# A change to a kernel

A Trainium2 kernel in Tile for eight cores. Each change is traced through the code before it is run; then its result is given, and at the end why.

## The inputs

From the reference program:

~~~python
D_MODEL = 1024
BATCH = 1
SEQ = 512
DEPTH = 2
CHUNK = 64
HEAD_DIM = 64
ROPE_THETA = 10000.0
EPS = 1e-6
A_Q_HEADS = (D_MODEL // 2) // HEAD_DIM
A_KV_HEADS = A_Q_HEADS // 4
A_WINDOW = 128
A_PREV_CHUNKS = A_WINDOW // CHUNK
B_KEY_DIM = 128
B_VAL_DIM = 128
B_HEADS = (D_MODEL // 2) // B_VAL_DIM
B_BLOCK = 32
C_HEADS = D_MODEL // HEAD_DIM
C_PREV_CHUNKS = 8
REL_CLIP = 128
D_FF = 2816
CONV_WIDTH = 3
A_Q_DIM = A_Q_HEADS * HEAD_DIM
A_KV_DIM = A_KV_HEADS * HEAD_DIM
B_QK_DIM = B_HEADS * B_KEY_DIM
B_V_DIM = B_HEADS * B_VAL_DIM
EVEN_IN = A_Q_DIM + 2 * A_KV_DIM + 2 * B_QK_DIM + 2 * B_V_DIM
EVEN_MIX = A_Q_DIM + B_V_DIM
EVEN_SPLITS = (A_Q_DIM,
               A_Q_DIM + A_KV_DIM,
               A_Q_DIM + 2 * A_KV_DIM,
               A_Q_DIM + 2 * A_KV_DIM + B_QK_DIM,
               A_Q_DIM + 2 * A_KV_DIM + 2 * B_QK_DIM,
               A_Q_DIM + 2 * A_KV_DIM + 2 * B_QK_DIM + B_V_DIM)
C_DIM = C_HEADS * HEAD_DIM
ODD_IN = 3 * C_DIM
def setup_float32(seed: int = 0) -> dict:
    key = jax.random.key(0)
    ks = jax.random.split(key, 16)
    nrm = jax.random.normal
    x = nrm(ks[0], (BATCH, SEQ, D_MODEL), F32)
    even_w_in = nrm(ks[1], (N_EVEN, D_MODEL, EVEN_IN), F32) * D_MODEL ** -0.5
    even_w_out = nrm(ks[2], (N_EVEN, EVEN_MIX, D_MODEL), F32) * EVEN_MIX ** -0.5
    even_sinks = nrm(ks[3], (N_EVEN, A_Q_HEADS), F32) * 0.5
    hgrn_lb_logits = nrm(ks[4], (N_EVEN + 1, B_QK_DIM), F32) * 0.1
    hgrn_norm_w = 1.0 + 0.02 * nrm(ks[5], (N_EVEN, B_V_DIM), F32)
    odd_w_in = nrm(ks[6], (N_ODD, D_MODEL, ODD_IN), F32) * D_MODEL ** -0.5
    odd_w_out = nrm(ks[7], (N_ODD, C_DIM, D_MODEL), F32) * C_DIM ** -0.5
    odd_rel_bias = nrm(ks[8], (N_ODD, C_HEADS, 2 * REL_CLIP + 1), F32) * 0.1
    ffn_w_up = nrm(ks[9], (DEPTH, D_MODEL, 2 * D_FF), F32) * D_MODEL ** -0.5
    ffn_conv_w = nrm(ks[10], (DEPTH, CONV_WIDTH, D_FF), F32) * CONV_WIDTH ** -0.5
    ffn_conv_b = nrm(ks[11], (DEPTH, D_FF), F32) * 0.02
    ffn_w_down = nrm(ks[12], (DEPTH, D_FF, D_MODEL), F32) * D_FF ** -0.5
    norm_w = 1.0 + 0.02 * nrm(ks[13], (DEPTH, 4, D_MODEL), F32)
    return {"x": x, "even_w_in": even_w_in, "even_w_out": even_w_out, "even_sinks": even_sinks,
            "hgrn_lb_logits": hgrn_lb_logits, "hgrn_norm_w": hgrn_norm_w,
            "odd_w_in": odd_w_in, "odd_w_out": odd_w_out, "odd_rel_bias": odd_rel_bias,
            "ffn_w_up": ffn_w_up, "ffn_conv_w": ffn_conv_w, "ffn_conv_b": ffn_conv_b,
            "ffn_w_down": ffn_w_down, "norm_w": norm_w}
def setup_float32(seed=0):
    import zlib
    import numpy as np
    out = dict(_drawn_inputs(seed))
    spreads = {}
    factors = {'even_sinks': 8.0, 'hgrn_norm_w': 2.834, 'ffn_conv_b': 3.406}
    for name, (base, spread) in spreads.items():
        noise = np.random.default_rng([zlib.crc32(name.encode()), seed]).standard_normal(out[name].shape)
        drawn = base * np.exp(spread * noise) if base else spread * noise
        out[name] = __import__('jax').numpy.asarray(drawn.astype(out[name].dtype))
    for name, factor in factors.items():
        out[name] = (out[name] * factor).astype(out[name].dtype)
    return out
def setup_inputs():
    return {k: jnp.asarray(v).astype(jnp.bfloat16) for k, v in setup_float32(0).items()}
~~~

## The kernel

This version passes the check below.

~~~python
import numpy as np
import ml_dtypes
import concourse.bass as bass
from concourse import mybir
BF = mybir.dt.bfloat16
F32 = mybir.dt.float32
ACTF = mybir.ActivationFunctionType
ALU = mybir.AluOpType
AX = mybir.AxisListType
GROUPS = [list(range(8))]
EPS = 1e-6
S = 512
NH = 2
T = S // NH
NT = T // 128
FT = ((0, 128), (128, 128), (256, 96))
MASKED = -1e30
def input_shard_spec():
    r8 = ("core_a", "core_b", "hbm")
    return {
        "even_w_out": (None, None, r8),
        "odd_w_out": (None, None, r8),
        "ffn_w_down": (None, None, r8),
    }
def _const_table():
    ident = np.eye(128)
    rot = np.zeros((128, 128))
    for base in (0, 64):
        for d in range(32):
            rot[base + d + 32, base + d] = -1.0
            rot[base + d, base + d + 32] = 1.0
    maskT = np.zeros((128, 128))
    for m in range(128):
        for l in range(128):
            if m // 32 == l // 32 and m <= l:
                maskT[m, l] = 1.0
    amask = np.zeros((128, 256))
    amask[0:64, 0:64] = MASKED
    amask[64:128, 192:256] = MASKED
    inv = 10000.0 ** (-np.arange(0, 64, 2, dtype=np.float64) / 64)
    ang = np.arange(S)[None, :] * inv[:, None]
    cos = np.tile(np.cos(ang), (4, 1))
    sin = np.tile(np.sin(ang), (4, 1))
    return np.concatenate([ident, rot, maskT, amask, ident[::-1], cos, sin], axis=1).astype(ml_dtypes.bfloat16)
def kernel(tc, ins, outs):
    nc = tc.nc
    x = ins["x"][0]
    out = outs[0][0]
    ewi = ins["even_w_in"][0]
    ewo = ins["even_w_out"][0]
    owi = ins["odd_w_in"][0]
    owo = ins["odd_w_out"][0]
    wup = ins["ffn_w_up"]
    wdn = ins["ffn_w_down"]
    nw = ins["norm_w"]
    consts_d = nc.inline_tensor(_const_table(), name="consts_tab")
    identf_d = nc.inline_tensor(np.eye(128, dtype=np.float32), name="identf_tab")
    ext_d = nc.dram_tensor("relext", [2, 384], BF)
    from contextlib import ExitStack
    with ExitStack() as es:
        W = es.enter_context(tc.sbuf_pool(name="wts", bufs=1))
        P1 = es.enter_context(tc.sbuf_pool(name="act1", bufs=1))
        P2 = es.enter_context(tc.sbuf_pool(name="act2", bufs=2))
        PS = es.enter_context(tc.psum_pool(name="acc", bufs=4))
        PT = es.enter_context(tc.psum_pool(name="tps", bufs=2))
        def acc():
            return PS.tile([128, 512], F32, tag="acc", name="acc")
        def small():
            return PT.tile([128, 512], F32, tag="small", name="small")
        def smallb(shape):
            return PT.tile(shape, BF, tag="tpb", name="tpb")
        xin = P1.tile([128, 4, 1024], BF, name="xin")
        cst = W.tile([128, 1792], BF, name="cst")
        rows = P1.tile([128, 128], BF, name="rows")
        warm = W.tile([128, 512], BF, name="warm")
        nc.vector.memset(warm[:], 0.0)
        nc.vector.memset(rows[:], 0.0)
        we = W.tile([128, 8, 640], BF, name="we")
        def load_x(t, eng):
            eng.dma_start(out=xin[:, t, :], in_=x[t * 128:(t + 1) * 128, :])
        def load_we(c0, n, src):
            nc.sync.dma_start(out=we[:, :, c0:c0 + n], in_=ewi[:, bass.ds(src, n)].rearrange("(k p) c -> p k c", p=128))
        load_x(0, nc.sync)
        load_x(1, nc.scalar)
        nc.scalar.dma_start(out=cst[:, 0:768], in_=consts_d[:, 0:768])
        nc.scalar.preload_act_table(ACTF.Tanh)
        pid = nc.sync.partition_id()
        b2 = pid // 2
        load_we(0, 128, b2 * 128 + 1280)
        load_x(2, nc.sync)
        load_x(3, nc.sync)
        nc.sync.dma_start(out=rows[0:8, :], in_=nw[0, 0, :].rearrange("(k p) -> k p", p=128))
        nc.sync.dma_start(out=rows[8:16, :], in_=nw.rearrange("l n d -> (l n) d")[:, bass.ds(pid * 128, 128)])
        nc.sync.dma_start(out=rows[16:18, :], in_=ins["hgrn_lb_logits"][:, bass.ds(b2 * 128, 128)])
        nc.sync.dma_start(out=rows[18:19, 0:64], in_=ins["hgrn_norm_w"][:, bass.ds(pid * 64, 64)])
        load_we(384, 64, pid * 64 + 2304)
        load_we(128, 128, b2 * 128 + 768)
        load_we(256, 64, pid * 64)
        load_we(320, 64, (pid // 4) * 64 + 512)
        load_we(448, 64, pid * 64 + 1792)
        load_we(512, 64, b2 * 256 - pid * 64 + 1856)
        load_we(576, 64, (pid // 4) * 64 + 640)
        nc.sync.dma_start(out=cst[:, 768:1792], in_=consts_d[:, 768:1792])
        sink1 = P1.tile([1, 1], BF, name="sink1")
        nc.sync.dma_start(out=sink1[:], in_=ins["even_sinks"][:, bass.ds(pid, 1)])
        xown = P1.tile([128, 4, 128], BF, name="xown")
        nc.sync.dma_start(out=xown[:], in_=x[:, bass.ds(pid * 128, 128)].rearrange("(t p) c -> p t c", p=128))
        weo = W.tile([128, 8, 128], BF, name="weo")
        nc.sync.dma_start(out=weo[0:64], in_=ewo[512:1024, :].rearrange("(r p) c -> p r c", p=64))
        nc.sync.dma_start(out=weo[64:128], in_=ewo[0:512, :].rearrange("(r p) c -> p r c", p=64))
        rows2 = P1.tile([128, 128], BF, name="rows2")
        nc.gpsimd.memset(rows2[:], 0.0)
        cw = ins["ffn_conv_w"].rearrange("l t f -> (l t) f")
        cb = ins["ffn_conv_b"]
        for j, (o, n) in enumerate(FT):
            nc.sync.dma_start(out=rows2[8 * j:6 + 8 * j, 0:n], in_=cw[:, bass.ds(pid * 352 + o, n)])
            nc.sync.dma_start(out=rows2[6 + 8 * j:8 + 8 * j, 0:n], in_=cb[:, bass.ds(pid * 352 + o, n)])
        wl = P1.tile([1, 128], BF, name="wl")
        nc.sync.dma_start(out=wl[:], in_=nw[1, 3:4, bass.ds(pid * 128, 128)])
        identf = W.tile([128, 128], F32, name="identf")
        nc.sync.dma_start(out=identf[:], in_=identf_d[:, :])
        ident = cst[:, 0:128]
        rotm = cst[:, 128:256]
        maskT = cst[:, 256:384]
        amask = cst[:, 384:640]
        flip = cst[:, 640:768]
        cosT = cst[:, 768:1280]
        sinT = cst[:, 1280:1792]
        wu = [W.tile([128, 8, 704], BF, name=f"wu{l}") for l in range(2)]
        wd = [[W.tile([n, 8, 128], BF, name=f"wd{l}_{j}") for j, (o, n) in enumerate(FT)] for l in range(2)]
        wo = W.tile([128, 8, 384], BF, name="wo")
        woo = W.tile([128, 8, 128], BF, name="woo")
        def load_ffn(l):
            for v in range(2):
                for kk in range(2):
                    nc.sync.dma_start(
                        out=wu[l][:, kk * 4:kk * 4 + 4, v * 352:(v + 1) * 352],
                        in_=wup[l, kk * 512:(kk + 1) * 512, bass.ds(pid * 352 + v * 2816, 352)].rearrange("(k p) c -> p k c", p=128))
            for j, (o, n) in enumerate(FT):
                nc.sync.dma_start(out=wd[l][j][:], in_=wdn[l].rearrange("(r q) c -> q r c", q=352)[o:o + n])
        load_ffn(0)
        for i in range(3):
            nc.sync.dma_start(out=wo[:, :, i * 128:(i + 1) * 128],
                              in_=owi[:, bass.ds(pid * 128 + i * 1024, 128)].rearrange("(k p) c -> p k c", p=128))
        relr = P1.tile([2, 384], BF, name="relr")
        nc.sync.dma_start(out=relr[:, 0:256], in_=ins["odd_rel_bias"][0, bass.ds(pid * 2, 2), 1:257])
        nc.gpsimd.tensor_copy(relr[:, 256:384], relr[:, 255:256].to_broadcast([2, 128]))
        nc.sync.dma_start(out=ext_d[:, :], in_=relr[:])
        braw = P1.tile([128, 2, 256], BF, name="braw")
        bT = W.tile([128, 2, 256], BF, name="bT")
        for h in range(2):
            base = ext_d[h, 0:1]
            src = bass.AP(tensor=base.tensor, offset=base.offset, ap=[[1, 128], [1, 256]])
            nc.sync.dma_start(out=braw[:, h, :], in_=src)
        nc.sync.dma_start(out=woo[:], in_=owo.rearrange("(r p) c -> p r c", p=128))
        load_ffn(1)
        onesb = W.tile([128, 128], BF, name="onesb")
        nc.vector.memset(onesb[:], 1.0)
        ones_r = W.tile([128, 2], BF, name="ones_r")
        nc.vector.memset(ones_r[:, 0:1], 1.0 / 1024)
        nc.vector.memset(ones_r[:, 1:2], 2.0 / 1024)
        ones128 = W.tile([128, 64], BF, name="ones128")
        nc.vector.memset(ones128[:], 1.0 / 128)
        mhalf = W.tile([128, 8], F32, name="mhalf")
        nc.gpsimd.memset(mhalf[:], -0.5)
        epsc = W.tile([128, 1], F32, name="epsc")
        nc.gpsimd.memset(epsc[:], EPS)
        epsr = W.tile([128, NT, 4], F32, name="epsr")
        nc.gpsimd.memset(epsr[:], 0.0)
        nc.gpsimd.memset(epsr[:, :, 0:1], EPS / 8)
        nc.gpsimd.memset(epsr[:, :, 3:4], EPS / 8)
        scanm = W.tile([128, 256], BF, name="scanm")
        nc.gpsimd.memset(scanm[:], 1.0)
        nc.gpsimd.memset(scanm.rearrange("p (n l) -> p n l", l=32)[:, :, 0:1], 0.0)
        wps = acc()
        for _ in range(12):
            nc.tensor.matmul(wps[:], lhsT=warm[:, 0:128], rhs=warm[:], start=True, stop=True)
        xst = P1.tile([128, 8], F32, name="xst")
        xT = [P2.tile([128, 8, T], BF, name=f"xT{i}", tag=f"yg{i}", bufs=1) for i in range(NH)]
        sqs = P2.tile([128, 2, 1024], BF, name="sqs", tag="og81", bufs=1)
        rsd = P1.tile([128, 8], F32, name="rsd")
        xdg = [P1.tile([128, 128], BF, name=f"xdg{t}") for t in range(4)]
        def first_stats(t):
            sq = sqs[:, t % 2, :]
            if t % 2 == 0:
                nc.scalar.activation(sq, xin[:, t, :], ACTF.Square, scale=1.0 / 32, accum_out=xst[:, t:t + 1])
            else:
                nc.vector.scalar_tensor_tensor(out=sq, in0=xin[:, t, :], scalar=1.0 / 1024, in1=xin[:, t, :], op0=ALU.mult, op1=ALU.mult, accum_out=xst[:, t:t + 1])
            nc.vector.tensor_scalar(out=rsd[:, t:t + 1], in0=xst[:, t:t + 1], scalar1=EPS, scalar2=None, op0=ALU.add)
            nc.gpsimd.tensor_tensor(out=rsd[:, 4 + t:5 + t], in0=rsd[:, t:t + 1], in1=mhalf[:, 0:1], op=ALU.pow)
            nc.vector.tensor_scalar(out=xdg[t][:], in0=ident, scalar1=rsd[:, 4 + t:5 + t], scalar2=None, op0=ALU.mult)
        colf = W.tile([128, 64], F32, name="colf")
        nw0 = lambda k: colf[:, k:k + 1]
        nwc = lambda l, i: colf[:, 8 + 4 * l + i:9 + 4 * l + i]
        def first_transpose(i):
            for k in range(8):
                tp = acc()
                for t in range(NT):
                    tt = i * NT + t
                    nc.tensor.matmul(tp[:, t * 128:(t + 1) * 128], lhsT=xin[:, tt, k * 128:(k + 1) * 128], rhs=xdg[tt][:], start=True, stop=True)
                if k % 2 == 0:
                    nc.scalar.activation(xT[i][:, k, :], tp[:, 0:T], ACTF.Copy, scale=nw0(k))
                else:
                    nc.vector.tensor_scalar(out=xT[i][:, k, :], in0=tp[:, 0:T], scalar1=nw0(k), scalar2=None, op0=ALU.mult)
        first_stats(0)
        first_stats(1)
        tpc = smallb([128, 1024])
        nc.tensor.transpose(tpc[:, 0:128], rows[:], ident)
        nc.vector.tensor_copy(colf[:, 0:32], tpc[:, 0:32])
        first_transpose(0)
        first_stats(2)
        first_stats(3)
        lbt = P1.tile([128, 8], F32, name="lbt")
        nc.vector.tensor_tensor(out=lbt[:, 0:1], in0=colf[:, 16:17], in1=colf[:, 17:18], op=ALU.subtract)
        nc.scalar.activation(lbt[:, 1:2], lbt[:, 0:1], ACTF.Tanh, scale=0.5)
        nc.vector.tensor_scalar(out=lbt[:, 2:3], in0=lbt[:, 1:2], scalar1=0.25, scalar2=0.75, op0=ALU.mult, op1=ALU.add)
        nc.vector.tensor_scalar(out=lbt[:, 3:4], in0=lbt[:, 1:2], scalar1=-0.25, scalar2=0.25, op0=ALU.mult, op1=ALU.add)
        nc.vector.tensor_scalar(out=lbt[:, 4:5], in0=lbt[:, 3:4], scalar1=-1.0, scalar2=None, op0=ALU.mult)
        nc.vector.tensor_scalar(out=lbt[:, 5:6], in0=colf[:, 18:19], scalar1=0.5, scalar2=None, op0=ALU.mult)
        A_lb, B_lb, nB_lb, wgh = (lbt[:, i:i + 1] for i in (2, 3, 4, 5))
        def attn_tile(qT, kT, p0, qi, k_lo, bias, V, vcol, sink_ap, opsum, orow):
            kts = list(range(k_lo, qi + 1))
            nk = len(kts) * 128
            sp = acc()
            q_ap = qT[p0:p0 + 64, qi * 128:(qi + 1) * 128]
            nc.tensor.matmul(sp[:, 0:nk], lhsT=q_ap, rhs=kT[p0:p0 + 64, k_lo * 128:(qi + 1) * 128], start=True, stop=False)
            if qi > k_lo:
                nc.tensor.matmul(sp[:, nk - 256:nk - 128], lhsT=bias[:, 128:256], rhs=flip, start=False, stop=False)
            nc.tensor.matmul(sp[:, nk - 128:nk], lhsT=bias[:, 0:128], rhs=flip, start=False, stop=True)
            st = P2.tile([128, 8], F32, name="ast", tag="ast", bufs=4)
            nc.vector.reduce_max(out=st[:, 0:1], in_=sp[:, 0:nk], axis=AX.X, negate=True)
            nm = st[:, 0:1]
            if sink_ap is not None:
                nc.vector.tensor_scalar(out=st[:, 1:2], in0=st[:, 0:1], scalar1=sink_ap[:, 1:2], scalar2=None, op0=ALU.min)
                nm = st[:, 1:2]
            Pm = P2.tile([128, 512], BF, name="Pm", tag="Pm", bufs=3)
            nc.scalar.activation(Pm[:, 0:nk], sp[:, 0:nk], ACTF.Exp, bias=nm, accum_out=st[:, 2:3])
            den = st[:, 2:3]
            if sink_ap is not None:
                nc.scalar.activation(st[:, 3:4], sink_ap[:, 0:1], ACTF.Exp, bias=nm)
                nc.vector.tensor_tensor(out=st[:, 4:5], in0=st[:, 2:3], in1=st[:, 3:4], op=ALU.add)
                den = st[:, 4:5]
            nc.vector.reciprocal(out=st[:, 5:6], in_=den)
            Pn = P2.tile([128, 512], BF, name="Pn", tag="Pn", bufs=3)
            nc.vector.tensor_scalar(out=Pn[:, 0:nk], in0=Pm[:, 0:nk], scalar1=st[:, 5:6], scalar2=None, op0=ALU.mult)
            tp = smallb([128, 1024])
            for i in range(len(kts)):
                nc.tensor.transpose(tp[:, i * 128:(i + 1) * 128], Pn[:, i * 128:(i + 1) * 128], ident)
            PTs = P2.tile([128, 512], BF, name="PTs", tag="PTs", bufs=3)
            if qi % 2 == 0:
                nc.vector.tensor_copy(PTs[:, 0:nk], tp[:, 0:nk])
            else:
                nc.scalar.copy(PTs[:, 0:nk], tp[:, 0:nk])
            for i, kt in enumerate(kts):
                nc.tensor.matmul(opsum[orow:orow + 64, 0:128], lhsT=V[kt][:, vcol:vcol + 64], rhs=PTs[:, i * 128:(i + 1) * 128],
                                 start=(i == 0), stop=(i == len(kts) - 1))
        h = [P1.tile([128, T], F32, name=f"h_{i}") for i in range(NH)]
        hsq = [P1.tile([128, T], BF, name=f"hsq_{i}") for i in range(NH)]
        w2 = W.tile([128, 4, 2], BF, name="w2")
        def init_h():
            tph = smallb([128, 1024])
            for t in range(4):
                nc.tensor.transpose(tph[:, t * 128:(t + 1) * 128], xown[:, t, :], ident)
            for i in range(NH):
                nc.vector.tensor_copy(h[i][:], tph[:, i * T:(i + 1) * T])
                nc.scalar.activation(hsq[i][:], h[i][:], ACTF.Square)
            for p, (l, a) in enumerate(((0, 1), (0, 3), (1, 1), (1, 3))):
                nc.vector.memset(w2[:, p, 0:1], 1.0 / 1024)
                nc.vector.scalar_tensor_tensor(out=w2[:, p, 1:2], in0=nwc(l, a), scalar=1.0 / 1024, in1=nwc(l, a), op0=ALU.mult, op1=ALU.mult)
        def post(z, i, p, w_post, w_next):
            sa = P2.tile([128, T], BF, name="sa", tag="sa")
            sc = P2.tile([128, T], BF, name="sc", tag="sc")
            zw = P2.tile([128, T], F32, name="zw", tag="lf")
            sps = small()
            sv = sps[:, 0:4 * NT].rearrange("p (t s) -> p t s", s=4)
            for t in range(NT):
                nc.tensor.matmul(sv[:, t, 3:4], lhsT=hsq[i][:, t * 128:(t + 1) * 128], rhs=ones_r[:, 0:1], start=True, stop=True)
            nc.scalar.activation(sa[:], z, ACTF.Square)
            nc.vector.scalar_tensor_tensor(out=sc[:], in0=z, scalar=w_post, in1=h[i][:], op0=ALU.mult, op1=ALU.mult)
            for t in range(NT):
                nc.tensor.matmul(sv[:, t, 0:2], lhsT=sa[:, t * 128:(t + 1) * 128], rhs=w2[:, p, :], start=True, stop=True)
            for t in range(NT):
                nc.tensor.matmul(sv[:, t, 2:3], lhsT=sc[:, t * 128:(t + 1) * 128], rhs=ones_r[:, 1:2], start=True, stop=True)
            stp = P2.tile([128, 4 * NT], F32, name="stp", tag="stp")
            nc.vector.tensor_tensor(out=stp[:], in0=sps[:, 0:4 * NT], in1=epsr.rearrange("p t s -> p (t s)"), op=ALU.add)
            stg = P2.tile([128, 8, 4 * NT], F32, name="stg", tag="stg")
            allgather(stg[:], stp[:], f"st{i}")
            nc.scalar.activation(zw[:], z, ACTF.Copy, scale=w_post)
            st = P2.tile([128, NT, 4], F32, name="pst", tag="pst")
            nc.vector.reduce_sum(out=st.rearrange("p t s -> p (t s)"), in_=stg.rearrange("p r s -> p s r"), axis=AX.X)
            rr = P2.tile([128, 2, NT], F32, name="rr", tag="rr")
            u = P2.tile([128, NT], F32, name="u", tag="u")
            rz, rh = rr[:, 0, :], rr[:, 1, :]
            nc.gpsimd.tensor_tensor(out=rz, in0=st[:, :, 0], in1=mhalf[:, 0:NT], op=ALU.pow)
            dg = P2.tile([128, 2, NT, 128], BF, name="dg", tag="lnm")
            bc = small()
            def bcast(a):
                for t in range(NT):
                    nc.vector.tensor_scalar(out=dg[:, a, t, :], in0=ident, scalar1=rr[:, a, t:t + 1], scalar2=None, op0=ALU.mult)
                nc.tensor.matmul(bc[:, a * T:(a + 1) * T], lhsT=onesb[:], rhs=dg[:, a].rearrange("p t q -> p (t q)"), start=True, stop=True)
            nc.vector.tensor_tensor(out=u[:], in0=st[:, :, 1], in1=rz, op=ALU.mult)
            nc.vector.tensor_tensor(out=u[:], in0=u[:], in1=st[:, :, 2], op=ALU.add)
            nc.vector.tensor_tensor(out=u[:], in0=u[:], in1=rz, op=ALU.mult)
            nc.vector.tensor_tensor(out=u[:], in0=u[:], in1=st[:, :, 3], op=ALU.add)
            nc.vector.tensor_scalar(out=u[:], in0=u[:], scalar1=EPS, scalar2=None, op0=ALU.max)
            nc.gpsimd.tensor_tensor(out=rh, in0=u[:], in1=mhalf[:, 0:NT], op=ALU.pow)
            bcast(0)
            t1 = P2.tile([128, T], F32, name="t1", tag="cum")
            nc.vector.tensor_tensor(out=t1[:], in0=bc[:, 0:T], in1=zw[:], op=ALU.mult)
            nc.vector.tensor_tensor(out=h[i][:], in0=t1[:], in1=h[i][:], op=ALU.add)
            bcast(1)
            y = P2.tile([128, T], BF, name="y", tag="y")
            nc.vector.scalar_tensor_tensor(out=y[:], in0=h[i][:], scalar=w_next, in1=bc[:, T:2 * T], op0=ALU.mult, op1=ALU.mult)
            yg = P2.tile([128, 8, T], BF, name="yg", tag=f"yg{i}", bufs=1)
            allgather(yg[:], y[:], f"y{i}")
            if p < 2:
                nc.scalar.activation(hsq[i][:], h[i][:], ACTF.Square)
            return yg
        htok = [P1.tile([128, NT, 128], F32, name=f"htok{i}") for i in range(NH)]
        def to_tokens(i):
            tp = small()
            for t in range(NT):
                nc.tensor.transpose(tp[:, t * 128:(t + 1) * 128], h[i][:, t * 128:(t + 1) * 128], identf[:])
            nc.vector.tensor_copy(htok[i].rearrange("p t f -> p (t f)"), tp[:, 0:T])
        def post_last(z, i, wrow):
            stp = P2.tile([128, NT], F32, name="stpl", tag="stpl")
            sa = P2.tile([128, T], BF, name="sa", tag="sa")
            for t in range(NT):
                nc.scalar.activation(sa[:, t * 128:(t + 1) * 128], z[:, t * 128:(t + 1) * 128], ACTF.Square, scale=1.0 / 32, accum_out=stp[:, t:t + 1])
            stg = P2.tile([128, 8, NT], F32, name="stgl", tag="stgl")
            allgather(stg[:], stp[:], f"st{i}")
            zw = P2.tile([128, NT, 128], F32, name="zwl", tag="th")
            nc.vector.tensor_tensor(out=zw[:], in0=z.rearrange("p (t f) -> p t f", t=NT), in1=wrow.unsqueeze(1).to_broadcast([128, NT, 128]), op=ALU.mult)
            st = P2.tile([128, 2, NT], F32, name="pstl", tag="pstl")
            nc.vector.reduce_sum(out=st[:, 0, :], in_=stg.rearrange("p r s -> p s r"), axis=AX.X)
            nc.vector.tensor_scalar(out=st[:, 0, :], in0=st[:, 0, :], scalar1=EPS, scalar2=None, op0=ALU.add)
            nc.gpsimd.tensor_tensor(out=st[:, 1, :], in0=st[:, 0, :], in1=mhalf[:, 0:NT], op=ALU.pow)
            ot = P2.tile([128, NT, 128], BF, name="ot", tag="ot")
            for t in range(NT):
                nc.vector.scalar_tensor_tensor(out=ot[:, t, :], in0=zw[:, t, :], scalar=st[:, 1, t:t + 1], in1=htok[i][:, t, :], op0=ALU.mult, op1=ALU.add)
            og = P2.tile([128, NT, 8, 128], BF, name="og", tag=f"og8{i}", bufs=1)
            allgather(og[:], ot[:], f"y{i}", "R p t f -> S p t R f")
            for t in range(NT):
                eng = nc.sync if t % 2 == 0 else nc.scalar
                eng.dma_start(out=out[i * T + t * 128:i * T + (t + 1) * 128, :], in_=og[:, t].rearrange("p r f -> p (r f)"))
        def proj(c0, m, rhs_tile, wt, cols=T):
            p = acc()
            for k in range(8):
                nc.tensor.matmul(p[0:m, 0:cols], lhsT=wt[:, k, c0:c0 + m], rhs=rhs_tile[:, k, :], start=(k == 0), stop=(k == 7))
            return p[0:m, 0:cols]
        def half(name, dt, rows=128, cols=T):
            return P2.tile([rows, cols], dt, name=name, tag=name)
        NB = T // 32
        th, gs, tg = [None] * NH, [None] * NH, [None] * NH
        def mix_gates(i):
            fps = proj(0, 128, xT[i], we)
            th[i] = half("th", F32)
            nc.scalar.activation(th[i][:], fps, ACTF.Tanh, scale=0.5)
            gps = proj(384, 64, xT[i], we)
            tg[i] = half("tg", F32, 64)
            nc.scalar.activation(tg[i][:], gps, ACTF.Tanh, scale=0.5)
            gs[i] = half("gs", F32, 64)
            nc.vector.scalar_tensor_tensor(out=gs[i][:], in0=tg[i][:], scalar=1.0, in1=gps, op0=ALU.add, op1=ALU.mult)
        sink = W.tile([128, 2], F32, name="sink")
        def sink_setup():
            sps = small()
            nc.tensor.matmul(sps[:, 0:1], lhsT=onesb[0:1, :], rhs=sink1[:], start=True, stop=True)
            nc.vector.tensor_copy(sink[:, 0:1], sps[:, 0:1])
            nc.vector.tensor_scalar(out=sink[:, 1:2], in0=sps[:, 0:1], scalar1=-1.0, scalar2=None, op0=ALU.mult)
        stf = [P1.tile([128, 128], F32, name=f"stf{i}") for i in range(2)]
        sbf = P2.tile([128, 16, 128], BF, name="sbf", tag="gg1_2", bufs=1)
        qr = P1.tile([64, 512], BF, name="qr")
        kr = P1.tile([64, 512], BF, name="kr")
        it = P1.tile([128, 4, 192], BF, name="it")
        opay = [P1.tile([128, T], BF, name=f"opay{i}") for i in range(NH)]
        def mix0(i):
            c = slice(i * T, (i + 1) * T)
            kk = half("kk", F32)
            nc.gpsimd.tensor_scalar(out=kk[:], in0=th[i][:], scalar1=nB_lb, scalar2=B_lb, op0=ALU.mult, op1=ALU.add)
            lf = half("lf", F32)
            nc.scalar.activation(lf[:], th[i][:], ACTF.Ln, scale=B_lb, bias=A_lb)
            cum = half("cum", F32)
            nc.vector.tensor_tensor_scan(out=cum[:], data0=scanm[:], data1=lf[:], initial=0.0, op0=ALU.mult, op1=ALU.add)
            ec = half("ec", F32)
            nc.scalar.activation(ec[:], cum[:], ACTF.Exp)
            en = half("en", F32)
            nc.scalar.activation(en[:], cum[:], ACTF.Exp, scale=-1.0)
            qps = proj(128, 128, xT[i], we)
            qd = half("qd", BF)
            nc.vector.tensor_tensor(out=qd[:], in0=qps, in1=ec[:], op=ALU.mult)
            kd = half("kd", BF)
            nc.vector.tensor_tensor(out=kd[:], in0=kk[:], in1=en[:], op=ALU.mult)
            ke = P2.tile([128, NB, 32], BF, name="ke", tag="ke")
            ec3 = ec.rearrange("p (n l) -> p n l", l=32)
            nc.vector.tensor_tensor(out=ke[:], in0=kd.rearrange("p (n l) -> p n l", l=32), in1=ec3[:, :, 31:32].to_broadcast([128, NB, 32]), op=ALU.mult)
            ips = acc()
            for t in range(NT):
                for k in range(8):
                    nc.tensor.matmul(ips[:, t * 192:(t + 1) * 192], lhsT=xT[i][:, k, t * 128:(t + 1) * 128], rhs=we[:, k, 448:640], start=(k == 0), stop=(k == 7), skip_group_check=True)
            nc.scalar.copy(it[:, i * NT:(i + 1) * NT, :].rearrange("p t e -> p (t e)"), ips[:, 0:NT * 192])
            qkps = proj(256, 128, xT[i], we)
            qk = half("qk", BF)
            nc.scalar.activation(qk[0:64, :], qkps[0:64, :], ACTF.Copy, scale=0.125)
            nc.scalar.copy(qk[64:128, :], qkps[64:128, :])
            keT = P2.tile([128, NT, 128], BF, name="keT", tag="keT")
            tpk = smallb([128, 1024])
            for t in range(NT):
                nc.tensor.transpose(tpk[:, t * 128:(t + 1) * 128], ke[:, t * 4:t * 4 + 4, :].rearrange("p n l -> p (n l)"), ident)
            nc.vector.tensor_copy(keT.rearrange("p t e -> p (t e)"), tpk[:, 0:T])
            sps2 = acc()
            for t in range(NT):
                nc.tensor.matmul(sps2[:, t * 128:(t + 1) * 128], lhsT=kd[:, t * 128:(t + 1) * 128], rhs=qd[:, t * 128:(t + 1) * 128], start=(t == 0), stop=True, skip_group_check=True)
            sT = P2.tile([128, NT, 128], BF, name="sT", tag="sT")
            nc.vector.tensor_tensor(out=sT[:], in0=sps2[:, 0:T].rearrange("p (t l) -> p t l", t=NT), in1=maskT.unsqueeze(1).to_broadcast([128, NT, 128]), op=ALU.mult)
            rps = acc()
            nc.tensor.matmul(rps[:, 0:T], lhsT=rotm, rhs=qk[:], start=True, stop=True)
            r1, r2 = half("r1", BF), half("r2", BF)
            nc.gpsimd.tensor_tensor(out=r1[:], in0=qk[:], in1=cosT[:, c], op=ALU.mult)
            for n in range(NB * i, min(NB * i + NB, 15)):
                t, b = n // 4, n % 4
                kv = small()
                nc.tensor.matmul(kv[:, 0:128], lhsT=keT[32 * b:32 * b + 32, t - i * NT, :], rhs=it[32 * b:32 * b + 32, t, 0:128], start=True, stop=True)
                cur, prv = stf[n % 2], stf[(n + 1) % 2]
                if n == 0:
                    nc.vector.tensor_copy(cur[:], kv[:, 0:128])
                else:
                    m = n - NB * i
                    nc.vector.scalar_tensor_tensor(out=cur[:], in0=prv[:], scalar=ec[:, m * 32 + 31:m * 32 + 32], in1=kv[:, 0:128], op0=ALU.mult, op1=ALU.add)
                nc.gpsimd.tensor_copy(sbf[:, n + 1, :], cur[:])
            ops = acc()
            for t in range(NT):
                nc.tensor.matmul(ops[:, t * 128:(t + 1) * 128], lhsT=it[:, i * NT + t, 0:128], rhs=sT[:, t, :], start=(t == 0), stop=False, skip_group_check=True)
            for n in range(max(1, NB * i), NB * i + NB):
                m = n - NB * i
                nc.tensor.matmul(ops[:, m * 32:(m + 1) * 32], lhsT=sbf[:, n, :], rhs=qd[:, m * 32:(m + 1) * 32], start=False, stop=(m == NB - 1), skip_group_check=True)
            nc.vector.tensor_tensor(out=r2[:], in0=rps[:, 0:T], in1=sinT[:, c], op=ALU.mult)
            nc.vector.tensor_tensor(out=qr[:, c], in0=r1[0:64], in1=r2[0:64], op=ALU.add)
            nc.vector.tensor_tensor(out=kr[:, c], in0=r1[64:128], in1=r2[64:128], op=ALU.add)
            osq = half("osq", BF)
            nc.scalar.activation(osq[:], ops[:, 0:T], ACTF.Square)
            msp = acc()
            nc.tensor.matmul(msp[0:64, 0:T], lhsT=ones128[:], rhs=osq[:], start=True, stop=True)
            lnm = half("lnm", F32, 64)
            nc.scalar.activation(lnm[:], msp[0:64, 0:T], ACTF.Ln, bias=epsc[0:64])
            rms = half("rms", F32, 64)
            nc.scalar.activation(rms[:], lnm[:], ACTF.Exp, scale=-0.5)
            ob = half("ob", F32, 64)
            nc.vector.scalar_tensor_tensor(out=ob[:], in0=ops[0:64, 0:T], scalar=wgh[0:64], in1=gs[i][:], op0=ALU.mult, op1=ALU.mult)
            nc.vector.tensor_tensor(out=opay[i][0:64, :], in0=ob[:], in1=rms[:], op=ALU.mult)
            for t in range(NT):
                qi = i * NT + t
                op = small()
                attn_tile(qr, kr, 0, qi, max(0, qi - 1), amask, [it[:, u, :] for u in range(4)], 128, sink, op, 64)
                nc.scalar.copy(opay[i][64:128, t * 128:(t + 1) * 128], op[64:128, 0:128])
        def allgather(dst, src, stream, pattern="R p f -> S p R f"):
            with tc.collective(replica_groups=GROUPS, shared_outs=[dst], sems=1, stream=stream) as cc:
                (recv,) = cc.sems
                cc.remote_dma_broadcast_einops(dst, src, remote_sem=recv, repeat=pattern)
                cc.wait_inc(recv, 16, acquire=[dst])
        def out_proj(i, pay, wt):
            og = P2.tile([128, 8, T], BF, name="og8", tag=f"og8{i}", bufs=1)
            allgather(og[:], pay[:], f"o{i}")
            z = acc()
            for k in range(8):
                nc.tensor.matmul(z[:, 0:T], lhsT=wt[:, k, :], rhs=og[:, k, :], start=(k == 0), stop=(k == 7))
            return z[:, 0:T]
        tpc2 = smallb([128, 1024])
        nc.tensor.transpose(tpc2[:, 0:128], rows2[:], ident)
        nc.vector.tensor_copy(colf[:, 32:56], tpc2[:, 0:24])
        convw = lambda l, t, j, n: colf[0:n, 32 + 8 * j + 3 * l + t:33 + 8 * j + 3 * l + t]
        convb = lambda l, j, n: colf[0:n, 38 + 8 * j + l:39 + 8 * j + l]
        gpay = [[P1.tile([128, T], BF, name=f"gpay{i}_{j}") for j in range(3)] for i in range(NH)]
        for i in range(NH):
            nc.gpsimd.memset(gpay[i][2][96:128, :], 0.0)
        us = [[P1.tile([128, T + 2], BF, name=f"us{i}_{j}") for j in range(3)] for i in range(NH)]
        for j in range(3):
            nc.gpsimd.memset(us[0][j][:, 0:2], 0.0)
        def ffn_up(l, i, yg):
            gg = []
            for j, (o, n) in enumerate(FT):
                up = proj(o, n, yg, wu[l])
                vp = proj(352 + o, n, yg, wu[l])
                u = us[i][j]
                nc.scalar.copy(u[0:n, 2:T + 2], up[0:n, 0:T])
                if i > 0:
                    nc.vector.tensor_copy(u[0:n, 0:2], us[i - 1][j][0:n, T:T + 2])
                a = P2.tile([128, T], F32, name="ca", tag="kk")
                nc.vector.tensor_scalar(out=a[0:n], in0=u[0:n, 0:T], scalar1=convw(l, 0, j, n), scalar2=convb(l, j, n), op0=ALU.mult, op1=ALU.add)
                nc.vector.scalar_tensor_tensor(out=a[0:n], in0=u[0:n, 1:T + 1], scalar=convw(l, 1, j, n), in1=a[0:n], op0=ALU.mult, op1=ALU.add)
                nc.vector.scalar_tensor_tensor(out=a[0:n], in0=u[0:n, 2:T + 2], scalar=convw(l, 2, j, n), in1=a[0:n], op0=ALU.mult, op1=ALU.add)
                gl = P2.tile([128, T], F32, name="gl", tag="en")
                nc.scalar.activation(gl[0:n], a[0:n], ACTF.Gelu)
                nc.vector.tensor_tensor(out=gpay[i][j][0:n, :], in0=gl[0:n], in1=vp[0:n, 0:T], op=ALU.mult)
                g = P2.tile([128, 8, T], BF, name="gg", tag=f"gg{i}_{j}", bufs=1)
                allgather(g[:], gpay[i][j][:], f"g{i}")
                gg.append(g)
            return gg
        def ffn_down(l, i, gg):
            z = acc()
            for j, (o, n) in enumerate(FT):
                for r in range(8):
                    nc.tensor.matmul(z[:, 0:T], lhsT=wd[l][j][:, r, :], rhs=gg[j][0:n, r, :], start=(j == 0 and r == 0), stop=(j == 2 and r == 7))
            return z[:, 0:T]
        q1 = P1.tile([128, 512], BF, name="q1")
        k1 = P1.tile([128, 512], BF, name="k1")
        v1 = P1.tile([128, 4, 128], BF, name="v1")
        opay1 = [P1.tile([128, T], BF, name=f"opay1{i}") for i in range(NH)]
        def bias_setup():
            for hh in range(2):
                nc.vector.tensor_scalar(out=bT[:, hh, :], in0=braw[:, hh, :], scalar1=braw[:, hh, 255:256], scalar2=None, op0=ALU.subtract)
                nc.vector.memset(bT[0:64, hh, 0:64], MASKED)
        def in_proj1(i, yg):
            qp = proj(0, 128, yg, wo)
            nc.scalar.activation(q1[:, i * T:(i + 1) * T], qp, ACTF.Copy, scale=0.125)
            kp = proj(128, 128, yg, wo)
            nc.vector.tensor_copy(k1[:, i * T:(i + 1) * T], kp)
            vp = acc()
            for t in range(NT):
                for k in range(8):
                    nc.tensor.matmul(vp[:, t * 128:(t + 1) * 128], lhsT=yg[:, k, t * 128:(t + 1) * 128], rhs=wo[:, k, 256:384], start=(k == 0), stop=(k == 7), skip_group_check=True)
            nc.vector.tensor_copy(v1[:, i * NT:(i + 1) * NT, :].rearrange("p t e -> p (t e)"), vp[:, 0:T])
        def att1(i):
            for t in range(NT):
                qi = i * NT + t
                op = small()
                for hh in range(2):
                    attn_tile(q1, k1, hh * 64, qi, 0, bT[:, hh, :], [v1[:, c, :] for c in range(4)], hh * 64, None, op, hh * 64)
                nc.scalar.copy(opay1[i][:, t * 128:(t + 1) * 128], op[:, 0:128])
        def ffn_down_tok(l, i, gg):
            z = acc()
            for t in range(NT):
                for j, (o, n) in enumerate(FT):
                    for r in range(8):
                        nc.tensor.matmul(z[:, t * 128:(t + 1) * 128], lhsT=gg[j][0:n, r, t * 128:(t + 1) * 128], rhs=wd[l][j][:, r, :], start=(j == 0 and r == 0), stop=(j == 2 and r == 7), skip_group_check=True)
            return z[:, 0:T]
        first_transpose(1)
        mix_gates(0)
        mix_gates(1)
        nc.scalar.preload_act_table_set("natural_log_exp_and_others")
        sink_setup()
        mix0(0)
        mix0(1)
        init_h()
        yg = [None] * NH
        z = out_proj(0, opay[0], weo)
        yg[0] = post(z, 0, 0, nwc(0, 1), nwc(0, 2))
        z = out_proj(1, opay[1], weo)
        yg[1] = post(z, 1, 0, nwc(0, 1), nwc(0, 2))
        bias_setup()
        gg0 = ffn_up(0, 0, yg[0])
        z = ffn_down(0, 0, gg0)
        yg0 = post(z, 0, 1, nwc(0, 3), nwc(1, 0))
        gg1 = ffn_up(0, 1, yg[1])
        z = ffn_down(0, 1, gg1)
        in_proj1(0, yg0)
        yg1 = post(z, 1, 1, nwc(0, 3), nwc(1, 0))
        att1(0)
        z = out_proj(0, opay1[0], woo)
        yg0 = post(z, 0, 2, nwc(1, 1), nwc(1, 2))
        in_proj1(1, yg1)
        att1(1)
        z = out_proj(1, opay1[1], woo)
        gg0 = ffn_up(1, 0, yg0)
        yg1 = post(z, 1, 2, nwc(1, 1), nwc(1, 2))
        wrp = small()
        nc.tensor.matmul(wrp[:, 0:128], lhsT=onesb[0:1, :], rhs=wl[:], start=True, stop=True)
        wrow = W.tile([128, 128], BF, name="wrow")
        nc.scalar.copy(wrow[:], wrp[:, 0:128])
        to_tokens(0)
        z = ffn_down_tok(1, 0, gg0)
        post_last(z, 0, wrow)
        gg1 = ffn_up(1, 1, yg1)
        to_tokens(1)
        z = ffn_down_tok(1, 1, gg1)
        post_last(z, 1, wrow)
~~~

## The check

Each version is built for the chip and then run in the instruction-level simulator with its race detector on. The run must end, and the outputs must be finite and agree with the reference within bounds. A version can fail by a data race, a semaphore race, a deadlock, NaN or inf, wrong values, a read of memory that it has not written, or a refusal by the build. The simulator fills memory that was never written with NaN and refuses most reads of bytes that still belong to an earlier tile. Tile gives a tile its slot at its first write; tiles of one tag take their slots in the order in which the code first writes them, while other ready work may be reordered; a deadlock over slots is found when the kernel is built.

## Change 1, to the kernel above

~~~diff
--- before.py
+++ after.py
@@ -67,9 +67,11 @@
             return PS.tile([128, 512], F32, tag="acc", name="acc")
         def small():
             return PT.tile([128, 512], F32, tag="small", name="small")
+        def after(a, b):
+            tc.add_manual_dep(a.ins, b.ins.name, mybir.DependencyInfo(mybir.DependencyClass.NoSync, mybir.DependencyReason.DATA), reason="issue order")
         def smallb(shape):
             return PT.tile(shape, BF, tag="tpb", name="tpb")
-        xin = P1.tile([128, 4, 1024], BF, name="xin")
+        xin = P2.tile([128, 4, 1024], BF, name="xin", tag="wide", bufs=1)
         cst = W.tile([128, 1792], BF, name="cst")
         rows = P1.tile([128, 128], BF, name="rows")
         warm = W.tile([128, 512], BF, name="warm")
@@ -83,7 +85,7 @@
         load_x(0, nc.sync)
         load_x(1, nc.scalar)
         nc.scalar.dma_start(out=cst[:, 0:768], in_=consts_d[:, 0:768])
-        nc.scalar.preload_act_table(ACTF.Tanh)
+        nc.scalar.preload_act_table_set("exp_and_others")
         pid = nc.sync.partition_id()
         b2 = pid // 2
         load_we(0, 128, b2 * 128 + 1280)
@@ -115,6 +117,9 @@
         for j, (o, n) in enumerate(FT):
             nc.sync.dma_start(out=rows2[8 * j:6 + 8 * j, 0:n], in_=cw[:, bass.ds(pid * 352 + o, n)])
             nc.sync.dma_start(out=rows2[6 + 8 * j:8 + 8 * j, 0:n], in_=cb[:, bass.ds(pid * 352 + o, n)])
+        relr = P1.tile([2, 384], BF, name="relr")
+        nc.sync.dma_start(out=relr[:, 0:256], in_=ins["odd_rel_bias"][0, bass.ds(pid * 2, 2), 1:257])
+        nc.vector.tensor_copy(relr[:, 256:384], relr[:, 255:256].to_broadcast([2, 128]))
         wl = P1.tile([1, 128], BF, name="wl")
         nc.sync.dma_start(out=wl[:], in_=nw[1, 3:4, bass.ds(pid * 128, 128)])
         identf = W.tile([128, 128], F32, name="identf")
@@ -139,13 +144,10 @@
             for j, (o, n) in enumerate(FT):
                 nc.sync.dma_start(out=wd[l][j][:], in_=wdn[l].rearrange("(r q) c -> q r c", q=352)[o:o + n])
         load_ffn(0)
+        nc.sync.dma_start(out=ext_d[:, :], in_=relr[:])
         for i in range(3):
             nc.sync.dma_start(out=wo[:, :, i * 128:(i + 1) * 128],
                               in_=owi[:, bass.ds(pid * 128 + i * 1024, 128)].rearrange("(k p) c -> p k c", p=128))
-        relr = P1.tile([2, 384], BF, name="relr")
-        nc.sync.dma_start(out=relr[:, 0:256], in_=ins["odd_rel_bias"][0, bass.ds(pid * 2, 2), 1:257])
-        nc.gpsimd.tensor_copy(relr[:, 256:384], relr[:, 255:256].to_broadcast([2, 128]))
-        nc.sync.dma_start(out=ext_d[:, :], in_=relr[:])
         braw = P1.tile([128, 2, 256], BF, name="braw")
         bT = W.tile([128, 2, 256], BF, name="bT")
         for h in range(2):
@@ -175,20 +177,17 @@
         wps = acc()
         for _ in range(12):
             nc.tensor.matmul(wps[:], lhsT=warm[:, 0:128], rhs=warm[:], start=True, stop=True)
-        xst = P1.tile([128, 8], F32, name="xst")
         xT = [P2.tile([128, 8, T], BF, name=f"xT{i}", tag=f"yg{i}", bufs=1) for i in range(NH)]
         sqs = P2.tile([128, 2, 1024], BF, name="sqs", tag="og81", bufs=1)
-        rsd = P1.tile([128, 8], F32, name="rsd")
         xdg = [P1.tile([128, 128], BF, name=f"xdg{t}") for t in range(4)]
         def first_stats(t):
             sq = sqs[:, t % 2, :]
-            if t % 2 == 0:
-                nc.scalar.activation(sq, xin[:, t, :], ACTF.Square, scale=1.0 / 32, accum_out=xst[:, t:t + 1])
-            else:
-                nc.vector.scalar_tensor_tensor(out=sq, in0=xin[:, t, :], scalar=1.0 / 1024, in1=xin[:, t, :], op0=ALU.mult, op1=ALU.mult, accum_out=xst[:, t:t + 1])
-            nc.vector.tensor_scalar(out=rsd[:, t:t + 1], in0=xst[:, t:t + 1], scalar1=EPS, scalar2=None, op0=ALU.add)
-            nc.gpsimd.tensor_tensor(out=rsd[:, 4 + t:5 + t], in0=rsd[:, t:t + 1], in1=mhalf[:, 0:1], op=ALU.pow)
-            nc.vector.tensor_scalar(out=xdg[t][:], in0=ident, scalar1=rsd[:, 4 + t:5 + t], scalar2=None, op0=ALU.mult)
+            xst = P1.tile([128, 1], F32, name=f"xst{t}")
+            rsd = P1.tile([128, 2], F32, name=f"rsd{t}")
+            nc.scalar.activation(sq, xin[:, t, :], ACTF.Square, scale=1.0 / 32, accum_out=xst[:])
+            nc.gpsimd.tensor_scalar(out=rsd[:, 0:1], in0=xst[:], scalar1=EPS, scalar2=None, op0=ALU.add)
+            nc.gpsimd.tensor_tensor(out=rsd[:, 1:2], in0=rsd[:, 0:1], in1=mhalf[:, 0:1], op=ALU.pow)
+            nc.vector.tensor_scalar(out=xdg[t][:], in0=ident, scalar1=rsd[:, 1:2], scalar2=None, op0=ALU.mult)
         colf = W.tile([128, 64], F32, name="colf")
         nw0 = lambda k: colf[:, k:k + 1]
         nwc = lambda l, i: colf[:, 8 + 4 * l + i:9 + 4 * l + i]
@@ -198,7 +197,7 @@
                 for t in range(NT):
                     tt = i * NT + t
                     nc.tensor.matmul(tp[:, t * 128:(t + 1) * 128], lhsT=xin[:, tt, k * 128:(k + 1) * 128], rhs=xdg[tt][:], start=True, stop=True)
-                if k % 2 == 0:
+                if k % (4 - 2 * i) == 1:
                     nc.scalar.activation(xT[i][:, k, :], tp[:, 0:T], ACTF.Copy, scale=nw0(k))
                 else:
                     nc.vector.tensor_scalar(out=xT[i][:, k, :], in0=tp[:, 0:T], scalar1=nw0(k), scalar2=None, op0=ALU.mult)
@@ -212,7 +211,7 @@
         first_stats(3)
         lbt = P1.tile([128, 8], F32, name="lbt")
         nc.vector.tensor_tensor(out=lbt[:, 0:1], in0=colf[:, 16:17], in1=colf[:, 17:18], op=ALU.subtract)
-        nc.scalar.activation(lbt[:, 1:2], lbt[:, 0:1], ACTF.Tanh, scale=0.5)
+        tanhs = [nc.scalar.activation(lbt[:, 1:2], lbt[:, 0:1], ACTF.Tanh, scale=0.5)]
         nc.vector.tensor_scalar(out=lbt[:, 2:3], in0=lbt[:, 1:2], scalar1=0.25, scalar2=0.75, op0=ALU.mult, op1=ALU.add)
         nc.vector.tensor_scalar(out=lbt[:, 3:4], in0=lbt[:, 1:2], scalar1=-0.25, scalar2=0.25, op0=ALU.mult, op1=ALU.add)
         nc.vector.tensor_scalar(out=lbt[:, 4:5], in0=lbt[:, 3:4], scalar1=-1.0, scalar2=None, op0=ALU.mult)
@@ -355,10 +354,10 @@
         def mix_gates(i):
             fps = proj(0, 128, xT[i], we)
             th[i] = half("th", F32)
-            nc.scalar.activation(th[i][:], fps, ACTF.Tanh, scale=0.5)
+            tanhs.append(nc.scalar.activation(th[i][:], fps, ACTF.Tanh, scale=0.5))
             gps = proj(384, 64, xT[i], we)
             tg[i] = half("tg", F32, 64)
-            nc.scalar.activation(tg[i][:], gps, ACTF.Tanh, scale=0.5)
+            tanhs.append(nc.scalar.activation(tg[i][:], gps, ACTF.Tanh, scale=0.5))
             gs[i] = half("gs", F32, 64)
             nc.vector.scalar_tensor_tensor(out=gs[i][:], in0=tg[i][:], scalar=1.0, in1=gps, op0=ALU.add, op1=ALU.mult)
         sink = W.tile([128, 2], F32, name="sink")
@@ -367,7 +366,7 @@
             nc.tensor.matmul(sps[:, 0:1], lhsT=onesb[0:1, :], rhs=sink1[:], start=True, stop=True)
             nc.vector.tensor_copy(sink[:, 0:1], sps[:, 0:1])
             nc.vector.tensor_scalar(out=sink[:, 1:2], in0=sps[:, 0:1], scalar1=-1.0, scalar2=None, op0=ALU.mult)
-        stf = [P1.tile([128, 128], F32, name=f"stf{i}") for i in range(2)]
+        stf = P2.tile([128, 16, 128], F32, name="stf", tag="wide", bufs=1)
         sbf = P2.tile([128, 16, 128], BF, name="sbf", tag="gg1_2", bufs=1)
         qr = P1.tile([64, 512], BF, name="qr")
         kr = P1.tile([64, 512], BF, name="kr")
@@ -376,9 +375,9 @@
         def mix0(i):
             c = slice(i * T, (i + 1) * T)
             kk = half("kk", F32)
-            nc.gpsimd.tensor_scalar(out=kk[:], in0=th[i][:], scalar1=nB_lb, scalar2=B_lb, op0=ALU.mult, op1=ALU.add)
+            nc.vector.tensor_scalar(out=kk[:], in0=th[i][:], scalar1=nB_lb, scalar2=B_lb, op0=ALU.mult, op1=ALU.add)
             lf = half("lf", F32)
-            nc.scalar.activation(lf[:], th[i][:], ACTF.Ln, scale=B_lb, bias=A_lb)
+            after(nc.scalar.activation(lf[:], th[i][:], ACTF.Ln, scale=B_lb, bias=A_lb), lnset)
             cum = half("cum", F32)
             nc.vector.tensor_tensor_scan(out=cum[:], data0=scanm[:], data1=lf[:], initial=0.0, op0=ALU.mult, op1=ALU.add)
             ec = half("ec", F32)
@@ -415,18 +414,24 @@
             rps = acc()
             nc.tensor.matmul(rps[:, 0:T], lhsT=rotm, rhs=qk[:], start=True, stop=True)
             r1, r2 = half("r1", BF), half("r2", BF)
-            nc.gpsimd.tensor_tensor(out=r1[:], in0=qk[:], in1=cosT[:, c], op=ALU.mult)
+            nc.vector.tensor_tensor(out=r1[:], in0=qk[:], in1=cosT[:, c], op=ALU.mult)
+            kvs = {}
+            for t in range(NT):
+                kv = small()
+                for b in range(4):
+                    n = NB * i + 4 * t + b
+                    nc.tensor.matmul(kv[:, b * 128:(b + 1) * 128], lhsT=keT[32 * b:32 * b + 32, t, :], rhs=it[32 * b:32 * b + 32, i * NT + t, 0:128], start=True, stop=True, skip_group_check=True)
+                    kvs[n] = kv[:, b * 128:(b + 1) * 128]
             for n in range(NB * i, min(NB * i + NB, 15)):
-                t, b = n // 4, n % 4
-                kv = small()
-                nc.tensor.matmul(kv[:, 0:128], lhsT=keT[32 * b:32 * b + 32, t - i * NT, :], rhs=it[32 * b:32 * b + 32, t, 0:128], start=True, stop=True)
-                cur, prv = stf[n % 2], stf[(n + 1) % 2]
+                cur, prv = stf[:, n, :], stf[:, max(n - 1, 0), :]
                 if n == 0:
-                    nc.vector.tensor_copy(cur[:], kv[:, 0:128])
+                    nc.vector.tensor_copy(cur, kvs[n])
                 else:
                     m = n - NB * i
-                    nc.vector.scalar_tensor_tensor(out=cur[:], in0=prv[:], scalar=ec[:, m * 32 + 31:m * 32 + 32], in1=kv[:, 0:128], op0=ALU.mult, op1=ALU.add)
-                nc.gpsimd.tensor_copy(sbf[:, n + 1, :], cur[:])
+                    nc.vector.scalar_tensor_tensor(out=cur, in0=prv, scalar=ec[:, m * 32 + 31:m * 32 + 32], in1=kvs[n], op0=ALU.mult, op1=ALU.add)
+                if n % 4 == 3 or n == 14:
+                    lo = n - n % 4
+                    nc.scalar.copy(sbf[:, lo + 1:n + 2, :].rearrange("p n e -> p (n e)"), stf[:, lo:n + 1, :].rearrange("p n e -> p (n e)"))
             ops = acc()
             for t in range(NT):
                 nc.tensor.matmul(ops[:, t * 128:(t + 1) * 128], lhsT=it[:, i * NT + t, 0:128], rhs=sT[:, t, :], start=(t == 0), stop=False, skip_group_check=True)
@@ -536,7 +541,9 @@
         first_transpose(1)
         mix_gates(0)
         mix_gates(1)
-        nc.scalar.preload_act_table_set("natural_log_exp_and_others")
+        lnset = nc.scalar.preload_act_table_set("natural_log_exp_and_others")
+        for one in tanhs:
+            after(lnset, one)
         sink_setup()
         mix0(0)
         mix0(1)
~~~

### Trace

1. The hunks, in order.
 - A helper `after(a, b)` is added, and `xin` moves to pool `act2`, tag `wide`, one slot.
 - The first table preload names `exp_and_others`.
 - `relr` is loaded earlier. Its tail copy moves from GpSimd to VectorE, and the `ext_d` store now follows `load_ffn(0)`.
 - `first_stats` gets its own `xst{t}` and `rsd{t}`. All squares go to ScalarE and the EPS add goes to GpSimd.
 - `first_transpose` splits its engines by `k % (4 - 2 * i) == 1`.
 - The Tanh instructions are collected in `tanhs`. `lnset` is ordered after them, and each Ln after `lnset`.
 - `stf` becomes one `[128, 16, 128]` F32 tile on tag `wide`.
 - `kk` and `r1` move to VectorE.
 - The kv matmuls go four to a `small()` tile, at columns `b * 128`.
 - The `sbf` copies become grouped ScalarE copies.

2. Tag `wide`. `xin` takes 4 x 1024 x 2 = 8192 bytes per partition, and `stf` takes 16 x 128 x 4 = 8192, so the sizes match. Could the single slot deadlock? The first write of `stf` is the copy at n = 0 in `mix0(0)`. The last reads of `xin` are the matmuls of `first_transpose(1)`, written earlier, and they need only `xdg`, `colf`, `acc` banks and the `xT` slots. None of these depends on `stf`. The release therefore always arrives.

3. Ordering helper. `after(lnset, one)` makes the table preload follow each Tanh, and `after(Ln, lnset)` makes Ln follow the preload. `tanhs` holds one instruction from `lbt` and two from each of the two `mix_gates` calls, five in all, every one written before `lnset`. The edges point back in program order and all lie on ScalarE, so there is no cycle. `lnset` is bound before `mix0(0)` runs, so the closure finds it. The Trainium skill's ScalarE activation page lists tanh in `exp_and_others`.

4. `relr`. Row bytes 0:256 come from the DMA, and VectorE then fills 256:384 from column 255. The store to `ext_d` reads the full row, and it still precedes the two `braw` loads on the same sync queue in program order. The writers and readers are the same as before, so their dependencies are unchanged. Both copy operands start at partition 0 in SBUF, which VectorE accepts.

5. Statistics. `xst` is written through `accum_out` by ScalarE, with scale 1/32 squared giving 1/1024. GpSimd then adds EPS into `rsd[:, 0:1]` and applies pow into `rsd[:, 1:2]`. All of this is SBUF, so GpSimd can reach it. `mhalf` was memset before the first call. The `sqs` slices alternate by t % 2 as before, and t = 2 reuses slice 0 on the same engine.

6. Transposition split. For i = 0 the modulus is 4, so k = 1 and 5 go to ScalarE and the other six to VectorE. For i = 1 the modulus is 2, so the odd k go to ScalarE. Every k is still evacuated exactly once.

7. State recurrence. In `mix0(0)` n runs 0 to 7. n = 0 copies `kvs[0]`, and n = 3 has lo = 0 and copies `stf` 0..3 to `sbf` 1..4. n = 7 has lo = 4 and copies 4..7 to `sbf` 5..8. In `mix0(1)` n runs 8 to 14. n = 8 reads `stf[:, 7, :]` from the previous half with m = 0, and n = 11 fills `sbf` 9..12. n = 14 has lo = 12 and copies 12..14 to 13..15. The output matmuls read `sbf` 1..7 and then 8..15, all of them written. `stf` row 15 is never written and never read.

8. kv indices. At i = 1, t = 1, b = 3 the key is n = 15, which is computed and left unread. At i = 1, t = 0, b = 0 the key is 8, with `keT[0:32, 0, :]` and `it[0:32, 2, 0:128]`, matching the old t = 8 // 4 = 2. The values are right. Two `small` tiles are held per call, and there are two slots. The recurrence drains them before `op = small()` needs one, so the slots pose no deadlock.

9. The kv bank. The added lines are `kv = small()` once per t, then for b = 0..3 a matmul into `kv[:, b * 128:(b + 1) * 128]` with `lhsT=keT[32 * b:32 * b + 32, t, :]`. The tile is 512 fp32 = 2048 bytes, exactly one bank. Does each `start=True` harm its neighbours? It clears the bits of the bank and leaves the data, and no group accumulates later, so the values survive.

10. Can the four matmuls be in flight together? Each has K = 32, with operands starting at partitions 0, 32, 64 and 96, so they occupy row groups 0, 1, 2 and 3 of the array. Each writes all 128 output partitions, hence all four quadrants of one bank. The Trainium skill's TensorE page says matmuls in distinct row groups run concurrently, starting about 4 ns apart. Its PSUM page says different row tiles may not access one bank at the same time, that software must order them, and that four or more fp32 columns raise a collision. Here each writes 128 columns.

11. Does anything order them? They are consecutive on TensorE with no reader between b = 0 and b = 3. Tile gives two TensorE instructions in one bank only queue order, which does not cover different row tiles. `skip_group_check=True` adds no wait. In the old code each n took a new `small()`, so neighbours lay in the two alternating banks, and reuse of a bank had to wait for the VectorE read. That wait is gone within a group.

12. Other shared banks. `sps2`, `ips` and `ops` use K = 128 at row 0, apart from no row offset at all. In `attn_tile` a K = 64 product is followed by a K = 128 one that covers the same rows. The kv group is the only place with disjoint row tiles in one bank.

13. Weighing. The slot sharing, table ordering, state indices and moved operands close. The kv group leaves four row tiles writing one bank with nothing between them, from the first trip t = 0 of `mix0(0)`, on any schedule that issues them back to back. The numbers would otherwise agree, so the forecast is a PSUM bank conflict reported by the race detector.

Verdict before the run: it fails with a data race (chance of passing: 20 in 100).

### Result

The version failed with a data race.

~~~text
concourse.bass_interp.WorkerRaceCondition: Worker process crashed during simulation: 1 (exit code 1), 2 (exit code 1), 3 (exit code 1), 4 (exit code 1), 5 (exit code 1), 6 (exit code 1), 7 (exit code 1), 8 (exit code 1)
Worker 1 raised bass_rust.PsumBankConflict: PSUM bank conflict (core 0): PE WRITE(small_492) and the earlier PE WRITE(small_492) both use PSUM bank 7, partitions 0-31, and nothing orders them: the earlier instruction is PE instruction #238 and engine PE is only synchronized with PE instructions through #236. PSUM collision: two Tensor Engine matmuls from different row tiles (stationary operands at SBUF partitions 0 and 32, tiling mode 32x128) write the same PSUM bank quadrant (partitions 0-127 and 0-127) without ordering. The PE array runs different row tiles of one tiling mode concurrently; o [cut]
Prior Instruction I-493 :  PE Matmult out=[dt.float32@small_492_set:[[512, 128], [1, 128]]] in=[dt.bfloat16@it_309_set:[[768, 32], [1, 128]], dt.bfloat16@keT_477_set:[[256, 32], [1, 128]]] start_tensor_calc=True stop_tensor_calc=True tile_size=(32, 128) tile_position=(0, 0) ldweights=False  layer=timed_kernel
Current Instruction I-494 :  PE Matmult out=[dt.float32@small_492_set+128:[[512, 128], [1, 128]]] in=[dt.bfloat16@it_309_set+24576:[[768, 32], [1, 128]], dt.bfloat16@keT_477_set+8192:[[256, 32], [1, 128]]] start_tensor_calc=True stop_tensor_calc=True tile_size=(32, 128) tile_position=(32, 0) ldweights=False  layer=timed_kernel
Prior Instruction Traceback:
File "kernel.py", line 548, in kernel
mix0(0)
File "kernel.py", line 423, in mix0
nc.tensor.matmul(kv[:, b * 128:(b + 1) * 128], lhsT=keT[32 * b:32 * b + 32, t, :], rhs=it[32 * b:32 * b + 32, i * NT + t, 0:128], start=True, stop=True, skip_group_check=True)
~~~

## Trying a fix

Steps 10 and 11 found it. The message's I-493 and I-494 are b = 0 and b = 1 in `small_492`, bank 7, at tile positions (0, 0) and (32, 0), with PE synchronized only through #236. Each row tile needs its own `small()`, with a VectorE read before reuse.

~~~diff
--- before.py
+++ after.py
@@ -416,18 +416,14 @@
             r1, r2 = half("r1", BF), half("r2", BF)
             nc.vector.tensor_tensor(out=r1[:], in0=qk[:], in1=cosT[:, c], op=ALU.mult)
-            kvs = {}
-            for t in range(NT):
+            for n in range(NB * i, min(NB * i + NB, 15)):
+                t, b = divmod(n - NB * i, 4)
                 kv = small()
-                for b in range(4):
-                    n = NB * i + 4 * t + b
-                    nc.tensor.matmul(kv[:, b * 128:(b + 1) * 128], lhsT=keT[32 * b:32 * b + 32, t, :], rhs=it[32 * b:32 * b + 32, i * NT + t, 0:128], start=True, stop=True, skip_group_check=True)
-                    kvs[n] = kv[:, b * 128:(b + 1) * 128]
-            for n in range(NB * i, min(NB * i + NB, 15)):
+                nc.tensor.matmul(kv[:, 0:128], lhsT=keT[32 * b:32 * b + 32, t, :], rhs=it[32 * b:32 * b + 32, i * NT + t, 0:128], start=True, stop=True)
                 cur, prv = stf[:, n, :], stf[:, max(n - 1, 0), :]
                 if n == 0:
-                    nc.vector.tensor_copy(cur, kvs[n])
+                    nc.vector.tensor_copy(cur, kv[:, 0:128])
                 else:
                     m = n - NB * i
-                    nc.vector.scalar_tensor_tensor(out=cur, in0=prv, scalar=ec[:, m * 32 + 31:m * 32 + 32], in1=kvs[n], op0=ALU.mult, op1=ALU.add)
+                    nc.vector.scalar_tensor_tensor(out=cur, in0=prv, scalar=ec[:, m * 32 + 31:m * 32 + 32], in1=kv[:, 0:128], op0=ALU.mult, op1=ALU.add)
                 if n % 4 == 3 or n == 14:
                     lo = n - n % 4
~~~

Neighbouring row tiles now write different banks, and a `small` slot is rewritten only after VectorE has read it. The unread product for n = 15 disappears. PSUM stays at 4 + 2 + 2 = 8 banks, and each product is read directly after it is written, so two slots suffice. The `stf` history and grouped ScalarE copies remain. The stopped run could still hide a fault in the `wide` slot or the table order, but both trace clean, so a pass is likely. Chance of passing: 90 in 100.

The patched version passed the check.

The run confirms the patched version, which was not run on a chip, and with it the `wide` slot and the table order as kept. The patch cures the fault: neighbouring row tiles take different `small()` tiles. It gives up the four products per tile, and at most two products can be outstanding. The grouped `sbf` copies and the `stf` history stay. The code shows no other place to mend, and no run tested a kept hunk alone.

## Why change 1 failed

The rule is that of the Trainium skill's PSUM page: different row tiles may not access one PSUM bank at the same time, and software must order them. Queue order on TensorE is not enough, and `start=True` on each product does not help. Before the change each `n` took its own `small()` tile. Consecutive products fell in different banks of the two-slot tag, and a slot came back only after VectorE had read it.

A chip would be harmed: the same page measured error 1004 for such writes at four or more columns.

The trace in hindsight. Steps 9 to 11 decided it, and the message confirms the bank, the row tiles and the missing order. Step 4 is loose in two places: "Row bytes 0:256" are bf16 columns, 512 bytes, and "The writers and readers are the same as before" passes over the tail copy, whose writer is now VectorE; the regions written and read are unchanged. Step 12 holds in "a K = 64 product is followed by a K = 128 one that covers the same rows": even for the second head of `att1`, where `p0` is 64, the bias matmul covers all 128 rows. Its conclusion about the kv group holds too.

The slot questions of steps 2 and 8 are settled for the failing version, since a deadlock over slots is found when the kernel is built, and that version reached the simulator. Step 7 could not be settled by a run that stopped in `mix0(0)`. The patched version keeps the table ordering, the `stf` indices and the grouped `sbf` copies, and it passed.

To carry over. When a change packs several matmuls with K below 128 into one PSUM bank, compare the start partitions of their stationary operands: different row tiles of one tiling mode writing the same bank and quadrants need an ordering that TensorE's queue does not give.
